# A change to a kernel

A Trainium2 kernel in Tile for eight cores. Each change is traced through the code before it is run; then its result is given, and at the end why.

## The reference

~~~python
import math
import jax, jax.numpy as jnp
from jax import lax
import numpy as np
D_MODEL = 1024
BATCH = 1
SEQ = 2048
DEPTH = 1
HEAD_DIM = 64
CONV_WIDTH = D_MODEL // 2
CONV_GROUPS = CONV_WIDTH // HEAD_DIM
CONV_K = 3
LRU_WIDTH = D_MODEL
LRU_HEADS = LRU_WIDTH // HEAD_DIM
LRU_CONV_K = 4
LRU_C = 8.0
MIX_WIDTH = CONV_WIDTH + LRU_WIDTH
IN_COLS = 3 * CONV_WIDTH + 2 * LRU_WIDTH
D_FF = 4 * D_MODEL
EPS = 1e-6
kernel_name = "hymba_style_shortconv_rglru_block"
def rmsnorm(x, g):
    xf = x.astype(jnp.float32)
    y = xf * lax.rsqrt(jnp.mean(xf * xf, axis=-1, keepdims=True) + EPS)
    return (y * g.astype(jnp.float32)).astype(x.dtype)
def causal_dwconv(x, w):
    k_len = w.shape[0]
    s = x.shape[1]
    xp = jnp.pad(x, ((0, 0), (k_len - 1, 0), (0, 0)))
    y = w[0] * xp[:, 0:s]
    for k in range(1, k_len):
        y = y + w[k] * xp[:, k:k + s]
    return y
def block_diag_linear(x, w, b):
    bt, s, _ = x.shape
    xh = x.reshape(bt, s, LRU_HEADS, HEAD_DIM)
    y = jnp.einsum('bshi,hij->bshj', xh, w).reshape(bt, s, LRU_WIDTH)
    return y + b
def rg_lru(x, w_a, b_a, w_x, b_x, lam):
    r = jax.nn.sigmoid(block_diag_linear(x, w_a, b_a).astype(jnp.float32))
    i = jax.nn.sigmoid(block_diag_linear(x, w_x, b_x).astype(jnp.float32))
    log_a = -LRU_C * r * jax.nn.softplus(-lam.astype(jnp.float32))
    a = jnp.exp(log_a)
    mult = jnp.sqrt(-jnp.expm1(2.0 * log_a))
    bx = mult * (i * x.astype(jnp.float32))
    def combine(lhs, rhs):
        a1, b1 = lhs
        a2, b2 = rhs
        return a1 * a2, a2 * b1 + b2
    _, h = lax.associative_scan(combine, (a, bx), axis=1)
    return h.astype(x.dtype)
def setup_float32(seed: int = 0) -> dict:
    key = jax.random.key(0)
    ks = jax.random.split(key, 20)
    L = DEPTH
    nrm = jax.random.normal
    x = nrm(ks[0], (BATCH, SEQ, D_MODEL), jnp.float32)
    norm_mix_g = 1.0 + 0.02 * nrm(ks[1], (L, D_MODEL), jnp.float32)
    w_in = nrm(ks[2], (L, D_MODEL, IN_COLS), jnp.float32) * D_MODEL ** -0.5
    conv_w = nrm(ks[3], (L, CONV_K, CONV_WIDTH), jnp.float32) * CONV_K ** -0.5
    rnn_conv_w = nrm(ks[4], (L, LRU_CONV_K, LRU_WIDTH), jnp.float32) * LRU_CONV_K ** -0.5
    rnn_conv_b = 0.01 * nrm(ks[5], (L, LRU_WIDTH), jnp.float32)
    w_a = nrm(ks[6], (L, LRU_HEADS, HEAD_DIM, HEAD_DIM), jnp.float32) * HEAD_DIM ** -0.5
    b_a = 0.01 * nrm(ks[7], (L, LRU_WIDTH), jnp.float32)
    w_x = nrm(ks[8], (L, LRU_HEADS, HEAD_DIM, HEAD_DIM), jnp.float32) * HEAD_DIM ** -0.5
    b_x = 0.01 * nrm(ks[9], (L, LRU_WIDTH), jnp.float32)
    a_c = jax.random.uniform(ks[10], (L, LRU_WIDTH), jnp.float32, 0.9, 0.999)
    s = a_c ** (1.0 / LRU_C)
    lru_lambda = jnp.log(s) - jnp.log1p(-s)
    g_norm_conv = 1.0 + 0.02 * nrm(ks[11], (L, CONV_WIDTH), jnp.float32)
    g_norm_rnn = 1.0 + 0.02 * nrm(ks[12], (L, LRU_WIDTH), jnp.float32)
    w_out = nrm(ks[13], (L, MIX_WIDTH, D_MODEL), jnp.float32) * MIX_WIDTH ** -0.5
    norm_mlp_g = 1.0 + 0.02 * nrm(ks[14], (L, D_MODEL), jnp.float32)
    w_mlp_in = nrm(ks[15], (L, D_MODEL, D_FF), jnp.float32) * D_MODEL ** -0.5
    w_mlp_out = nrm(ks[16], (L, D_FF, D_MODEL), jnp.float32) * D_FF ** -0.5
    final_norm_g = 1.0 + 0.02 * nrm(ks[17], (D_MODEL,), jnp.float32)
    return {"x": x, "norm_mix_g": norm_mix_g, "w_in": w_in, "conv_w": conv_w,
            "rnn_conv_w": rnn_conv_w, "rnn_conv_b": rnn_conv_b,
            "w_a": w_a, "b_a": b_a, "w_x": w_x, "b_x": b_x,
            "lru_lambda": lru_lambda, "g_norm_conv": g_norm_conv,
            "g_norm_rnn": g_norm_rnn, "w_out": w_out, "norm_mlp_g": norm_mlp_g,
            "w_mlp_in": w_mlp_in, "w_mlp_out": w_mlp_out,
            "final_norm_g": final_norm_g}
def reference_float32(x, norm_mix_g, w_in, conv_w, rnn_conv_w, rnn_conv_b, w_a, b_a,
              w_x, b_x, lru_lambda, g_norm_conv, g_norm_rnn, w_out,
              norm_mlp_g, w_mlp_in, w_mlp_out, final_norm_g):
    split_pts = [CONV_WIDTH, 2 * CONV_WIDTH, 3 * CONV_WIDTH,
                 3 * CONV_WIDTH + LRU_WIDTH]
    for l in range(DEPTH):
        h = rmsnorm(x, norm_mix_g[l])
        u = jnp.einsum('bsd,dc->bsc', h, w_in[l])
        gate_b, gate_c, v, x_r, g = jnp.split(u, split_pts, axis=-1)
        y_conv = gate_b * causal_dwconv(gate_c * v, conv_w[l])
        xr = causal_dwconv(x_r, rnn_conv_w[l]) + rnn_conv_b[l]
        y_rnn = rg_lru(xr, w_a[l], b_a[l], w_x[l], b_x[l], lru_lambda[l])
        y_rnn = y_rnn * jax.nn.gelu(g)
        y = jnp.concatenate([rmsnorm(y_conv, g_norm_conv[l]),
                             rmsnorm(y_rnn, g_norm_rnn[l])], axis=-1)
        x = x + jnp.einsum('bsc,cd->bsd', y, w_out[l])
        h = rmsnorm(x, norm_mlp_g[l])
        z = jnp.square(jax.nn.relu(jnp.einsum('bsd,df->bsf', h, w_mlp_in[l])))
        x = x + jnp.einsum('bsf,fd->bsd', z, w_mlp_out[l])
    return rmsnorm(x, final_norm_g)
_drawn_inputs = setup_float32
def setup_float32(seed=0):
    import zlib
    import numpy as np
    out = dict(_drawn_inputs(seed))
    spreads = {}
    factors = {'b_a': 28.086,
     'b_x': 21.869,
     'g_norm_conv': 82.129,
     'g_norm_rnn': 62.939,
     'norm_mlp_g': 13.776,
     'final_norm_g': 23.358}
    for name, (base, spread) in spreads.items():
        noise = np.random.default_rng([zlib.crc32(name.encode()), seed]).standard_normal(out[name].shape)
        drawn = base * np.exp(spread * noise) if base else spread * noise
        out[name] = __import__('jax').numpy.asarray(drawn.astype(out[name].dtype))
    for name, factor in factors.items():
        out[name] = (out[name] * factor).astype(out[name].dtype)
    return out
def setup_inputs():
    return {k: jnp.asarray(v).astype(jnp.bfloat16) for k, v in setup_float32(0).items()}
def reference(**inputs):
    out = reference_float32(**{k: v.astype(jnp.float32) for k, v in inputs.items()})
    return jax.tree.map(lambda v: v.astype(jnp.bfloat16), out)
~~~

## The kernel

This version passes the check below.

~~~python
from contextlib import ExitStack
import numpy as np
from concourse import bass, mybir
from concourse.libnrt import (
    PhysicalAddress,
    get_dma_mask_from_physical,
    logical_to_physical_core_id,
)
from concourse.masks import make_identity
F32 = mybir.dt.float32
F32R = mybir.dt.float32r
BF16 = mybir.dt.bfloat16
ACT = mybir.ActivationFunctionType
ALU = mybir.AluOpType
AX = mybir.AxisListType
ENG = mybir.EngineType
D = 1024
T = 256
H = 4
EPS = 1e-6
ALL = [list(range(8))]
LNEXP = "natural_log_exp_and_others"
def input_shard_spec():
    return {}
def _core_table():
    t = np.zeros((8, 128, 65), np.float32)
    for core in range(8):
        t[core, :, 64] = float(core > 0)
        for c in range(core):
            for i in range(8):
                t[core, c * 8 + i, i * 8 + 8 - core + c] = 1.0
    return t
def _send_plan(arm):
    rank = arm.logical % 8
    first = arm.logical - rank
    phys = [logical_to_physical_core_id(first + r, arm.node_id_4 & 1, trn_type="TRN2") for r in range(8)]
    assert phys[rank] % 128 == arm.pa.phys % 128
    masks = [get_dma_mask_from_physical(p, phys[0]) for p in phys]
    return rank, phys[0], [[e for e in range(16) if m >> e & 1] for m in masks]
def kernel(tc, ins, outs):
    nc = tc.nc
    x = ins["x"][0]
    out = outs[0][0]
    w_in = ins["w_in"][0].rearrange("(k p) c -> p k c", p=128)
    w_out = ins["w_out"][0].rearrange("(k p) c -> p k c", p=128)
    w_m1 = ins["w_mlp_in"][0].rearrange("(k p) c -> p k c", p=128)
    w_m2 = ins["w_mlp_out"][0].rearrange("(k p) c -> p k c", p=128)
    table = nc.inline_tensor(_core_table(), name="core_table")
    with (
        tc.sbuf_pool(name="wts", bufs=20) as wpool,
        tc.sbuf_pool(name="const", bufs=1) as cpool,
        tc.sbuf_pool(name="work", bufs=2) as pool,
        tc.psum_pool(name="ps", bufs=8) as pp,
        tc.manual_schedule(engines={ENG.PE, ENG.Activation, ENG.DVE}),
    ):
        def bank(name):
            return pp.tile([128, 512], F32, tag="ps", name=name)
        nc.scalar.preload_act_table_set(LNEXP)
        pid = nc.sync.partition_id()
        big = cpool.tile([128, 32, T], BF16, tag="big", name="big")
        bx, gg, yg, ycn, yc = big[:, 0:8, :], big[:, 8:16, :], big[:, 16:24, :], big[:, 24:28, :], big[:, 28:32, :]
        warm = big[:, 28:30, :].rearrange("p a t -> p (a t)")
        nc.vector.memset(warm, 0.0)
        prms = [cpool.tile([128, 128], BF16, name=f"prm{i}") for i in range(4)]
        for t in prms:
            nc.vector.memset(t[:], 0.0)
        xh = pool.tile([H, D], BF16, tag="o1", bufs=1, name="xh")
        xhs = cpool.tile([128, D // 32], BF16, name="xhs")
        xt = cpool.tile([128, 2, D], BF16, name="xt")
        for b in range(2):
            nc.sync.dma_start(out=xt[:, b, :], in_=x[bass.ds(pid * T + b * 128, 128), :])
        row = {}
        def load_prm(eng, key, ap, g, r):
            n = ap.shape[0] * ap.shape[1] // 128
            eng.dma_start(out=prms[g][r:r + n, :], in_=ap.rearrange("a (k p) -> (a k) p", p=128))
            row[key] = g * 128 + r
            return r + n
        apid = nc.scalar.partition_id()
        halo = x[bass.ds((apid * T + 2048 - H) % 2048, H), :]
        nc.scalar.dma_start(out=xh[:, :], in_=halo)
        nc.scalar.dma_start(out=xhs[:, :], in_=halo.rearrange("h (s f) -> (h s) f", f=D // 32))
        identf = cpool.tile([128, 128], F32, name="identf")
        make_identity(nc, identf[:])
        load_prm(nc.gpsimd, "g_mix", ins["norm_mix_g"], 0, 0)
        bd = {}
        wi = {}
        def load_in(c, hh):
            w = wpool.tile([128, 8, 256], BF16, tag="w", name=f"wi{c}{hh}")
            nc.sync.dma_start(out=w[:], in_=w_in[:, :, c * 512 + hh * 256:c * 512 + (hh + 1) * 256])
            return w
        wi[3, 0] = wpool.tile([128, 8, 256], BF16, tag="w", name="wi30")
        for k in (0, 4):
            nc.sync.dma_start(out=wi[3, 0][:, k:k + 4, :], in_=w_in[:, k:k + 4, 1536:1792])
        for key in ("w_a", "w_x"):
            bd[key] = cpool.tile([128, 8, 128], BF16, name="bd_" + key)
        r = 0
        for g, group in enumerate(((("rw", ins["rnn_conv_w"][0]), ("lam", ins["lru_lambda"]), ("rb", ins["rnn_conv_b"])),
                                   (("b_a", ins["b_a"]), ("b_x", ins["b_x"]), ("cw", ins["conv_w"][0])),
                                   (("g_nc", ins["g_norm_conv"]), ("g_nr", ins["g_norm_rnn"]), ("g_mlp", ins["norm_mlp_g"])))):
            r = 0
            for key, ap in group:
                r = load_prm(nc.gpsimd, key, ap, g + 1, r)
        for key in ("w_a", "w_x"):
            nc.vector.memset(bd[key][:], 0.0)
        def load_bd(key):
            src = ins[key][0].rearrange("(j two) i o -> two i j o", two=2)
            nc.sync.dma_start(out=bd[key][0:64, :, 0:64], in_=src[0])
            nc.sync.dma_start(out=bd[key][64:128, :, 64:128], in_=src[1])
        ctab = cpool.tile([128, 65], F32, name="ctab")
        nc.sync.dma_start(out=ctab[:, :], in_=table[bass.ds(pid, 1), :, :].rearrange("o p c -> (o p) c"))
        wi[1, 0] = load_in(1, 0)
        load_bd("w_a")
        load_bd("w_x")
        wi[3, 1] = load_in(3, 1)
        for c, hh in ((2, 0), (4, 0), (0, 0), (4, 1), (1, 1), (2, 1), (0, 1), (5, 0), (5, 1), (6, 0), (6, 1)):
            wi[c, hh] = load_in(c, hh)
        def load_rows(src, i, name):
            w = wpool.tile([128, 2, 1024], BF16, tag="w", name=name)
            nc.sync.dma_start(out=w[:], in_=src[:, 2 * i:2 * i + 2, :])
            return w
        wo = [load_rows(w_out, i, f"wo{i}") for i in range(6)]
        gfin = {}
        for parts, n in ((1, D), (2, 512), (4, 256)):
            gfin[parts] = cpool.tile([128, n], BF16, name=f"gfin{parts}")
            src = ins["final_norm_g"].rearrange("(h d) -> h d", h=parts)
            m = 128 // parts
            for h in range(parts):
                nc.sync.dma_start(out=gfin[parts][h * m:(h + 1) * m, :], in_=src[h:h + 1, :].broadcast_to([m, n]))
        held = {}
        w1 = []
        def load_w1(lo, hi):
            for i in range(lo, hi):
                w = wpool.tile([128, 8, 256], BF16, tag="w", name=f"w1_{i}")
                ld = nc.sync.dma_start(out=w[:], in_=w_m1[:, :, i * 256:(i + 1) * 256])
                if i == lo and lo:
                    tc.add_manual_dep(ld.ins, held["hin"].ins.name,
                                      mybir.DependencyInfo(mybir.DependencyClass.Sync, mybir.DependencyReason.DATA))
                w1.append(w)
        load_w1(0, 2)
        wps = bank("warm")
        def warm_up(n):
            for _ in range(n):
                nc.tensor.matmul(wps[:], lhsT=warm[:, 0:128], rhs=warm, start=True, stop=True)
        warm_up(8)
        ident = cpool.tile([128, 128], BF16, name="ident")
        nc.vector.tensor_copy(ident[:], identf[:])
        ones = cpool.tile([128, 128], BF16, name="ones")
        nc.vector.memset(ones[:], 1.0)
        epsc = cpool.tile([128, 1], F32, name="epsc")
        nc.vector.memset(epsc[:], EPS)
        ss = cpool.tile([128, 6], F32, name="ss")
        nc.vector.memset(ss[:], 0.0)
        onesf = cpool.tile([128, 128], F32R, name="onesf")
        nc.vector.tensor_copy(onesf[:], ones[:])
        segs = cpool.tile([128, H], F32, name="segs")
        nc.vector.tensor_reduce(segs[:], identf[:].rearrange("a (h s) -> a h s", h=H), axis=AX.X, op=ALU.add)
        pps = pp.tile([128, 4, 128], BF16, tag="ps", name="pps")
        par = cpool.tile([128, 4, 128], F32, name="par")
        def to_cols(g, copy=nc.vector.tensor_copy):
            nc.tensor.transpose(pps[:, g, :], prms[g][:], ident[:])
            copy(par[:, g, 0:(8, 48, 28, 20)[g]], pps[:, g, 0:(8, 48, 28, 20)[g]])
        def col(key, j):
            return cols(key, j, 1)
        def cols(key, j, n):
            g, r = divmod(row[key] + j, 128)
            return par[:, g, r:r + n]
        xps = [pp.tile([128, 2, 512], BF16, tag="ps", name=f"xps{i}") for i in range(4)]
        def turn_rows(b):
            for d in range(8):
                nc.tensor.transpose(xps[d // 2][:, d % 2, H + b * 128:H + (b + 1) * 128], xt[:, b, d * 128:(d + 1) * 128], ident[:])
        turn_rows(0)
        every = [cpool.tile([64, 128], F32, name=f"every{b}") for b in range(2)]
        pay = cpool.tile([128, 2, 2, 4], F32, name="pay")
        junk = pool.tile([128, D], BF16, name="junk", bufs=1)
        junkv = pool.tile([128, D], BF16, tag="ob1", name="junkv", bufs=1)
        dss = cpool.tile([128, H + T], F32R, tag="rc", name="dss")
        rsps = bank("rsps")
        def diag_sum(c0, n, which, src):
            nc.vector.tensor_scalar_mul(dss[:, c0:c0 + n], src, ss[:, which:which + 1])
        def squares(b):
            nc.scalar.activation(junk[:, 0:512], xt[:, b, 0:512], ACT.Square, accum_out=ss[:, b:b + 1])
            nc.vector.scalar_tensor_tensor(junkv[:, 512:D], xt[:, b, 512:D], 1.0, xt[:, b, 512:D], ALU.mult, ALU.mult, accum_out=ss[:, 3 + b:4 + b])
        for b in range(2):
            squares(b)
        to_cols(0, nc.scalar.copy)
        for d in range(8):
            nc.tensor.transpose(xps[d // 2][:, d % 2, 0:H], xh[:, d * 128:(d + 1) * 128], ident[0:H, 0:H])
        turn_rows(1)
        warm_up(2)
        nc.vector.scalar_tensor_tensor(junkv[:, 0:D // 32], xhs[:], 1.0, xhs[:], ALU.mult, ALU.mult, accum_out=ss[:, 5:6])
        diag_sum(0, H, 5, segs[:])
        for b in range(2):
            nc.vector.tensor_add(ss[:, b:b + 1], ss[:, b:b + 1], ss[:, 3 + b:4 + b])
            diag_sum(H + b * 128, 128, b, identf[:])
        prs = [bank(f"xrps{i}") for i in range(2)]
        def first_two(k):
            for i in range(2):
                nc.tensor.matmul(prs[i][:, 0:H + T], lhsT=wi[3, 0][:, k, i * 128:(i + 1) * 128], rhs=xTg[:, k, :],
                                 start=(k == 0), stop=(k == 7))
        xT = cpool.tile([128, 4, T], BF16, name="xT")
        hT = cpool.tile([128, 8, H + T], BF16, tag="e4", name="hT")
        xTg = cpool.tile([128, 8, H + T], BF16, tag="c4", name="xTg")
        rsb = cpool.tile([128, H + T], F32, tag="rstd", name="rsb")
        def turned(k):
            src = xps[k // 2][:, k % 2, 0:H + T]
            if k < 2:
                nc.scalar.activation(xTg[:, k, :], src, ACT.Copy, scale=col("g_mix", k))
            else:
                nc.vector.tensor_scalar_mul(xTg[:, k, :], src, col("g_mix", k))
        for k in range(2):
            turned(k)
            first_two(k)
        nc.tensor.matmul(rsps[:, 0:H + T], lhsT=onesf[:], rhs=dss[:], start=True, stop=True)
        for k in range(2, 8):
            turned(k)
            if k < 3:
                nc.scalar.copy(xT[:, 0:2, :], xps[0][:, :, H:H + T])
        nc.scalar.activation(rsb[:], rsps[:, 0:H + T], ACT.Ln, scale=1.0 / D, bias=epsc[:])
        nc.scalar.activation(rsb[:], rsb[:], ACT.Exp, scale=-0.5)
        def normed(eng, k, n=1):
            return eng.tensor_mul(hT[:, k:k + n, :], xTg[:, k:k + n, :], rsb[:].unsqueeze(1).broadcast_to([128, n, H + T]))
        for k in range(2, 8):
            if k == 4:
                to_cols(1)
            first_two(k)
        nc.vector.tensor_scalar_mul(rsb[:, 0:H], rsb[:, 0:H], ctab[:, 64:65])
        for k in (2, 4, 6):
            last = normed(nc.gpsimd, k, 2)
        normed(nc.vector, 0, 2)
        def small_tile(name, n=8):
            return cpool.tile([128, n], F32, name=name)
        sp4, nsp4, sab, w1p, wm1, lnw, small, neg = (
            small_tile(n) for n in ("sp4", "nsp4", "sab", "w1p", "wm1", "lnw", "small", "neg"))
        hba = small_tile("hba", 16)
        lam = cols("lam", 0, 8)
        rdg = big[:, 22:24, :].rearrange("p a (b t) -> p (a b) t", b=2)
        def tap_diagonal(k):
            nc.scalar.activation(rdg[:, k, :], ident[:], ACT.Copy, scale=col("rw", 8 * k))
        nc.scalar.activation(sab[:], lam, ACT.Abs)
        tap_diagonal(0)
        nc.scalar.activation(sab[:], sab[:], ACT.Exp, scale=-1.0)
        tap_diagonal(1)
        nc.scalar.activation(w1p[:], sab[:], ACT.Copy, bias=1.0)
        tap_diagonal(2)
        nc.scalar.activation(lnw[:], w1p[:], ACT.Ln)
        tap_diagonal(3)
        nc.scalar.copy(xT[:, 2:4, :], xps[1][:, :, H:H + T])
        nc.scalar.preload_act_table(ACT.Tanh)
        softplus = [
            lambda: nc.vector.tensor_scalar(wm1[:], w1p[:], -1.0, 1e-30, ALU.add, ALU.max),
            lambda: nc.vector.reciprocal(wm1[:], wm1[:]),
            lambda: nc.vector.tensor_scalar(neg[:], lam, -4.0, 0.0, ALU.mult, ALU.max),
            lambda: nc.vector.scalar_tensor_tensor(wm1[:], wm1[:], 4.0, sab[:], ALU.mult, ALU.mult),
            lambda: nc.vector.scalar_tensor_tensor(small[:], w1p[:], 1.0, sab[:], ALU.is_equal, ALU.mult),
            lambda: nc.vector.tensor_mul(sp4[:], lnw[:], wm1[:]),
            lambda: nc.vector.scalar_tensor_tensor(neg[:], small[:], 4.0, neg[:], ALU.mult, ALU.add),
            lambda: nc.vector.tensor_add(sp4[:], sp4[:], neg[:]),
            lambda: nc.vector.tensor_scalar_mul(nsp4[:], sp4[:], -1.0),
        ]
        def taps(dst, raw, lo, cols, bias):
            ts = [pool.tile([128, T], BF16, tag=f"tap{k}", name=f"tap{k}") for k in range(4)]
            for k in range(3):
                nc.vector.tensor_scalar_mul(ts[k][:], raw[:, lo + k:lo + k + T], cols[k])
            nc.vector.tensor_scalar(ts[3][:], raw[:, lo + 3:lo + 3 + T], cols[3], bias, ALU.mult, ALU.add)
            nc.vector.tensor_add(ts[1][:], ts[0][:], ts[1][:])
            nc.vector.tensor_add(ts[3][:], ts[2][:], ts[3][:])
            nc.vector.tensor_add(dst, ts[1][:], ts[3][:])
        xr = cpool.tile([128, 8, T], BF16, tag="d4", name="xr")
        raws = {}
        def first_raw(j):
            raws[j] = pool.tile([128, H + T], BF16, tag="raw", bufs=3, name="raw")
            nc.vector.tensor_mul(raws[j][:], prs[j][:, 0:H + T], rsb[:])
        def taps_r(j):
            taps(xr[:, j, :], raws[j], 1, [col("rw", 8 * k + j) for k in range(4)], col("rb", j))
        first_raw(0)
        softplus[0]()
        softplus[2]()
        first_raw(1)
        softplus[1]()
        def conv_first():
            rps = bank("rtaps")
            for k in range(4):
                nc.tensor.matmul(rps[:, 0:T], lhsT=rdg[:, k, :], rhs=raws[0][:, 1 + k:1 + k + T], start=(k == 0), stop=(k == 3))
            for op in softplus[3:5]:
                op()
            nc.vector.tensor_scalar(xr[:, 0, :], rps[:, 0:T], col("rb", 0), None, ALU.add)
            for op in softplus[5:]:
                op()
            taps_r(1)
        cdg = big[:, 16:22, :].rearrange("p a (b t) -> p (a b) t", b=2)
        def diagonals_dve(j):
            for i in range(3 * j, 3 * j + 3):
                nc.vector.tensor_scalar_mul(cdg[:, i, :], ident[:], col("cw", 4 * (i - 3 * j) + j))
        def cw3(j):
            return cols("cw", 0, 12).rearrange("p (k j) -> p k j", j=4)[:, :, j:j + 1]
        def diagonals(j):
            nc.gpsimd.tensor_mul(cdg[:, 3 * j:3 * j + 3, :], ident[:].unsqueeze(1).broadcast_to([128, 3, 128]),
                                 cw3(j).broadcast_to([128, 3, 128]))
        def products(j):
            held["prod", j] = big[:, 16 + 3 * (j % 2):19 + 3 * (j % 2), :]
            w = held["cv", j][:, 2:2 + T]
            win = bass.AP(w.tensor, w.offset, [list(w.ap[0]), [1, 3], [1, T]])
            nc.gpsimd.tensor_mul(held["prod", j], win, cw3(j).broadcast_to([128, 3, T]))
        def add_taps(j):
            pr = held["prod", j]
            nc.vector.tensor_add(yc[:, j, :], pr[:, 0, :], pr[:, 1, :])
            nc.vector.tensor_add(yc[:, j, :], yc[:, j, :], pr[:, 2, :])
            nc.vector.tensor_mul(yc[:, j, :], yc[:, j, :], held["pb", j][:, 0:T])
        def late_cols():
            to_cols(2)
            nc.scalar.mul(hba[:], cols("b_a", 0, 16), 0.5)
        def gemm_in(dst, colstart, lo, src=hT):
            c, o = divmod(colstart, 512)
            hh, o = divmod(o, 256)
            for k in range(8):
                nc.tensor.matmul(dst, lhsT=wi[c, hh][:, k, o:o + 128], rhs=src[:, k, lo:H + T],
                                 start=(k == 0), stop=(k == 7))
        tg = cpool.tile([128, 8, 2, T], BF16, tag="b8", name="tg")
        av = cpool.tile([128, 8, T], F32, tag="a8", name="av")
        m2 = cpool.tile([128, 8, T], BF16, tag="c4", name="m2")
        sta = cpool.tile([128, 8], F32, name="sta")
        y2 = cpool.tile([128, 4, T], BF16, name="y2")
        def tile_r(j):
            if j > 1:
                ps = bank("xrps")
                gemm_in(ps[:, 0:H + T], 1536 + j * 128, 0)
                raws[j] = pool.tile([128, H + T], BF16, tag="raw", bufs=3, name="raw")
                nc.scalar.copy(raws[j][:], ps[:, 0:H + T])
                taps_r(j)
        def gates(j):
            pg = bank("gps")
            nc.tensor.matmul(pg[:, 0:T], lhsT=bd["w_a"][:, j, :], rhs=xr[:, j, :], start=True, stop=True)
            nc.tensor.matmul(pg[:, T:2 * T], lhsT=bd["w_x"][:, j, :], rhs=xr[:, j, :], start=True, stop=True)
            nc.scalar.activation(tg[:, j, 0, :], pg[:, 0:T], ACT.Tanh, scale=0.5, bias=hba[:, j:j + 1], accum_out=sta[:, j:j + 1])
            nc.scalar.activation(tg[:, j, 1, :], pg[:, T:2 * T], ACT.Tanh, scale=0.5, bias=hba[:, 8 + j:9 + j])
            nc.scalar.activation(av[:, j, :], tg[:, j, 0, :], ACT.Exp, scale=nsp4[:, j:j + 1], bias=nsp4[:, j:j + 1])
            if j % 2 == 0:
                held["e2", j // 2] = pool.tile([128, 2, T], BF16, name="e2")
                held["tv", j // 2] = pool.tile([128, 2, T], BF16, name="tv")
            e2, tv = held["e2", j // 2], held["tv", j // 2]
            nc.scalar.activation(tv[:, j % 2, :], tg[:, j, 0, :], ACT.Tanh, scale=sp4[:, j:j + 1], bias=sp4[:, j:j + 1])
            if j < 6:
                nc.gpsimd.tensor_mul(e2[:, j % 2, :], av[:, j, :], av[:, j, :])
            nc.gpsimd.tensor_mul(bx[:, j, :], tg[:, j, 1, :], xr[:, j, :])
            held["bx", j] = nc.gpsimd.tensor_add(bx[:, j, :], bx[:, j, :], xr[:, j, :])
        def post2(j):
            if j == 7:
                nc.vector.tensor_mul(held["e2", j // 2][:], av[:, 6:8, :], av[:, 6:8, :])
            if j % 2:
                nc.vector.scalar_tensor_tensor(m2[:, j - 1:j + 1, :], held["e2", j // 2][:], 1.0, held["tv", j // 2][:], ALU.add, ALU.mult)
        def tile_c(j):
            pc = bank("pgc")
            gemm_in(pc[:, 0:H + T], 512 + j * 128, 0, xTg if j < 2 else hT)
            held["gc", j] = pool.tile([128, H + T], BF16, name="gc")
            if j < 2:
                nc.vector.tensor_mul(held["gc", j][:], pc[:, 0:H + T], rsb[:])
            else:
                nc.vector.tensor_copy(held["gc", j][:], pc[:, 0:H + T])
        def tile_v(j):
            pv = bank("pv")
            gemm_in(pv[:, 0:H + T], 1024 + j * 128, 0)
            cv = pool.tile([128, H + T], BF16, name="cv")
            nc.vector.tensor_mul(cv[:], held["gc", j][:], pv[:, 0:H + T])
            held["cv", j] = cv
        def tile_b(j):
            pb = bank("pgb")
            gemm_in(pb[:, 0:T], j * 128, H)
            if j in (0, 1):
                held["pb", j] = pb
                return
            for k in range(3):
                nc.tensor.matmul(pb[:, T:2 * T], lhsT=cdg[:, 3 * j + k, :], rhs=held["cv", j][:, 2 + k:2 + k + T],
                                 start=(k == 0), stop=(k == 2), skip_group_check=True)
            bs = pool.tile([128, T], BF16, name="bs")
            (nc.vector.tensor_copy if j == 3 else nc.scalar.copy)(bs[:], pb[:, 0:T])
            nc.vector.tensor_mul(yc[:, j, :], bs[:], pb[:, T:2 * T])
        def square_c(j):
            if j < 2:
                nc.vector.tensor_mul(y2[:, j, :], yc[:, j, :], yc[:, j, :])
            else:
                nc.scalar.activation(y2[:, j, :], yc[:, j, :], ACT.Square)
        def tile_g(j):
            if j % 2 == 0:
                held["pg", j // 2] = bank("pgg")
            o = (j % 2) * T
            gemm_in(held["pg", j // 2][:, o:o + T], 2560 + j * 128, H)
        def gelu(q):
            nc.scalar.activation(gg[:, 2 * q:2 * q + 2, :], held["pg", q][:].rearrange("p (a t) -> p a t", a=2), ACT.Gelu_apprx_tanh)
        rc = cpool.tile([128, T], F32, tag="rc", name="rc")
        def conv_norm():
            rcps = bank("rcps")
            for j in range(4):
                nc.tensor.matmul(rcps[:, 0:T], lhsT=ones[:], rhs=y2[:, j, :], start=(j == 0), stop=(j == 3))
            nc.scalar.activation(rc[:], rcps[:, 0:T], ACT.Ln, scale=1.0 / 512, bias=epsc[:])
            nc.scalar.activation(rc[:], rc[:], ACT.Exp, scale=-0.5)
            nc.scalar.preload_act_table(ACT.Gelu_apprx_tanh)
        def scale_conv():
            for j in range(4):
                nc.vector.scalar_tensor_tensor(ycn[:, j, :], yc[:, j, :], col("g_nc", j), rc[:], ALU.mult, ALU.mult)
        def last_gates():
            asum = cpool.tile([128, 8], F32, name="asum")
            nc.vector.scalar_tensor_tensor(asum[:], sta[:], float(T), sp4[:], ALU.add, ALU.mult)
            nc.scalar.activation(pay[:, :, 0, :], asum[:].rearrange("p (b k) -> p b k", b=2), ACT.Exp, scale=-1.0)
            nc.scalar.preload_act_table(ACT.Sqrt)
            post2(7)
        def roots(q):
            nc.scalar.activation(m2[:, 4 * q:4 * q + 4, :], m2[:, 4 * q:4 * q + 4, :], ACT.Sqrt, scale=0.25)
        def scan_two(j0):
            if j0 == 0:
                held["hl"] = cpool.tile([128, 8, T], F32, tag="b8", name="hl")
            hl = held["hl"]
            for j in (j0, j0 + 1):
                (nc.vector if j < 2 else nc.gpsimd).tensor_mul(bx[:, j, :], bx[:, j, :], m2[:, j, :])
            for j in (j0, j0 + 1):
                nc.vector.tensor_tensor_scan(hl[:, j, :], av[:, j, :], bx[:, j, :], 0.0, ALU.mult, ALU.add)
            if j0 % 4:
                nc.vector.tensor_copy(pay[:, j0 // 4, 1, :], hl[:, j0 - 2:j0 + 2, T - 1])
        cH = cpool.tile([128, 2, 32], F32, name="carS")
        ch_ = cpool.tile([128, 32], F32, name="carH")
        carries = ExitStack()
        def send_carry(b):
            cps = bank("cps")
            nc.tensor.transpose(cps[0:8, 0:128], pay[:, b].rearrange("p a k -> p (a k)"), identf[:])
            mine = cpool.tile([8, 128], F32, name=f"mine{b}")
            nc.vector.tensor_copy(mine[:], cps[0:8, 0:128])
            if b == 0:
                held["cc"] = carries.enter_context(tc.collective(replica_groups=ALL, shared_outs=[e[:] for e in every], sems=2))
            cc = held["cc"]
            held["inc", b] = cc.remote_dma_broadcast_einops(every[b][:], mine[:], remote_sem=cc.sems[b], repeat="R p f -> S (R p) f")
            if b:
                for i in range(2):
                    cc.wait_inc(cc.sems[i], held["inc", i], acquire=[every[i][:]])
                carries.close()
        def combine_carries(b):
            hin_ps = bank("hinps")
            nc.tensor.matmul(hin_ps[:, 0:64], lhsT=every[b][:], rhs=ctab[0:64, 0:64], start=True, stop=True)
            nc.vector.tensor_copy(ch_[:], hin_ps[:, 32:64])
            held["hin"] = nc.vector.tensor_tensor_scan(cH[:, b, :], hin_ps[:, 0:32], ch_[:], 0.0, ALU.mult, ALU.add)
        def rstd_bcast(ps, n, name):
            rb = cpool.tile([128, T], F32, tag="rstd", name=name)
            nc.scalar.activation(rb[:], ps, ACT.Ln, scale=1.0 / n, bias=epsc[:])
            nc.scalar.activation(rb[:], rb[:], ACT.Exp, scale=-0.5)
            return rb
        seq = "r0 r1 c0 c1 r2 r3 v0 r4 v1 r5 b0 r6 b1 r7 c2 c3 v2 v3 b2 b3 g0 g1 g2 g3 g4 g5 g6 g7".split()
        fn = {"r": tile_r, "c": tile_c, "v": tile_v, "b": tile_b, "g": tile_g}
        before, after = {}, {}
        for i, s in enumerate(seq):
            n = int(s[1])
            if s[0] == "r":
                after.setdefault({1: 5}.get(n, i + 3), []).append((gates, n))
                if n < 7:
                    before.setdefault({1: 8, 3: 12, 5: 16}.get(n, i + 5), []).insert(0, (post2, n))
            if s[0] == "b":
                late = {0: 10, 1: 13}.get(n)
                if late is not None:
                    after.setdefault(late, []).append((add_taps, n))
                after.setdefault(late or i, []).append((square_c, n))
            if s[0] == "g" and n % 2:
                after.setdefault(max(i, 22 + n // 2), []).append((gelu, n // 2))
        after.setdefault(5, []).append((to_cols, 3))
        after.setdefault(17, []).append((diagonals_dve, 3))
        after.setdefault(17, []).append((last_gates,))
        after.setdefault(18, []).insert(0, (roots, 0))
        after.setdefault(19, []).append((roots, 1))
        after.setdefault(20, []).append((nc.scalar.preload_act_table_set, LNEXP))
        for q in range(4):
            before.setdefault((20, 21, 22, 23)[q], []).append((scan_two, 2 * q))
        after.setdefault(21, []).insert(0, (conv_norm,))
        after.setdefault(23, []).append((send_carry, 0))
        before.setdefault(24, []).append((scale_conv,))
        after.setdefault(25, []).insert(0, (send_carry, 1))
        after.setdefault(2, []).append((late_cols,))
        before.setdefault(3, []).append((conv_first,))
        after.setdefault(6, []).append((products, 0))
        after.setdefault(8, []).append((products, 1))
        after.setdefault(14, []).append((diagonals, 2))
        for i, s in enumerate(seq):
            for f, *n in before.get(i, []):
                f(*n)
            fn[s[0]](int(s[1]))
            for f, *n in after.get(i, []):
                f(*n)
        nc.scalar.preload_act_table_set(LNEXP)
        x2b = cpool.tile([128, 8, T], BF16, tag="e4", name="x2b")
        xc = cpool.tile([128, 8, T], BF16, name="xc")
        def conv_half(ps, d, first, resid):
            ds_ = slice(d * 128, (d + 1) * 128)
            if resid:
                for b in range(2):
                    nc.tensor.matmul(ps[:, b * 128:(b + 1) * 128], lhsT=xt[:, b, ds_], rhs=ident[:], start=(b == 0 and first), stop=False,
                                     skip_group_check=True)
            for k in range(4):
                nc.tensor.matmul(ps[:, 0:T], lhsT=wo[k // 2][:, k % 2, ds_], rhs=ycn[:, k, :], start=(k == 0 and not resid), stop=(k == 3),
                                 skip_group_check=True)
        yq = {}
        def recur(j):
            hs = pool.tile([128, T], BF16, bufs=3, name="hs")
            nc.vector.tensor_tensor_scan(hs[:], av[:, j, :], bx[:, j, :], cH[:, j // 4, 8 * (j % 4) + 7:8 * (j % 4) + 8], ALU.mult, ALU.add)
            yy = pool.tile([128, T], BF16, tag=f"tap{j % 4}", name="yy")
            nc.vector.tensor_mul(yy[:], hs[:], gg[:, j, :])
            held["yy", j] = yy
            if j == 7:
                square(j)
            nc.scalar.activation(yg[:, j, :], yy[:], ACT.Copy, scale=col("g_nr", j))
        def square(j):
            yy = held["yy", j]
            yq[j] = pool.tile([128, T], BF16, bufs=5, name="yq")
            if j >= 6:
                nc.scalar.activation(yq[j][:], yy[:], ACT.Square)
                return
            nc.gpsimd.tensor_mul(yq[j][:], yy[:], yy[:])
            if j % 2:
                nc.gpsimd.tensor_add(yq[j][:], yq[j][:], yq[j - 1][:])
        for d in range(8):
            ps = bank("wops")
            conv_half(ps, d, True, d > 3)
            if d < 4:
                nc.vector.tensor_add(xc[:, d, :], ps[:, 0:T], xT[:, d, :])
            else:
                nc.scalar.copy(xc[:, d, :], ps[:, 0:T])
            if d == 0:
                combine_carries(0)
            if d in (1, 3):
                recur(d // 2)
            if d == 4:
                combine_carries(1)
        load_w1(2, 16)
        w2 = [load_rows(w_m2, i, f"w2_{i}") for i in range(16)]
        accs = [bank(f"acc{i}") for i in range(4)]
        rrps = bank("rrps")
        def sums(j):
            nc.tensor.matmul(rrps[:, 0:T], lhsT=ones[:], rhs=yq[j][:], start=(j == 1), stop=(j == 7))
        sums_at = {(3, 2): 1, (4, 4): 3, (5, 2): 5, (5, 3): 6, (5, 5): 7}
        square(0)
        square(1)
        def rnn_half(j, lo, hi):
            for d in range(lo, hi):
                nc.tensor.matmul(accs[d // 2][:, (d % 2) * T:(d % 2 + 1) * T],
                                 lhsT=wo[2 + j // 2][:, j % 2, d * 128:(d + 1) * 128], rhs=yg[:, j, :],
                                 start=(j == 0 and d % 2 == 0), stop=(j == 7), skip_group_check=True)
                if (j, d) in sums_at:
                    sums(sums_at[j, d])
        for j in range(6):
            recur(j + 2)
            if j < 5:
                square(j + 2)
            if j < 4:
                nc.scalar.activation(x2b[:, j, :], xc[:, j, :], ACT.Copy, scale=col("g_mlp", j))
            rnn_half(j, 0, 8)
        rnn_half(6, 0, 4)
        rnn_half(7, 0, 2)
        rnn_half(6, 4, 8)
        rnn_half(7, 2, 8)
        rr = rstd_bcast(rrps[:, 0:T], 1024, "rr")
        for j in range(4, 8):
            nc.scalar.activation(x2b[:, j, :], xc[:, j, :], ACT.Copy, scale=col("g_mlp", j))
        x2g = cpool.tile([128, 8, T], BF16, tag="d4", name="x2g")
        def gated(dst, d, scale):
            acc = accs[d // 2][:, (d % 2) * T:(d % 2 + 1) * T]
            if scale is None:
                nc.vector.tensor_mul(dst, rr[:], acc)
            else:
                nc.vector.scalar_tensor_tensor(dst, acc, scale, rr[:], ALU.mult, ALU.mult)
        for d in range(9):
            if d < 8:
                gated(x2g[:, d, :], d, col("g_mlp", d))
            if d != 1:
                e = max(d - 1, 0)
                nc.vector.tensor_add(x2g[:, e, :], x2g[:, e, :], x2b[:, e, :])
        for d in range(8):
            gated(x2b[:, d, :], d, None)
            nc.vector.tensor_add(x2b[:, d, :], x2b[:, d, :], xc[:, d, :])
        zs = [cpool.tile([128, 16, T], BF16, tag=t, name="z" + t) for t in ("a8", "b8")]
        def z(f):
            return zs[f // 16][:, f % 16, :]
        def m1(ps, f, k, **kw):
            i = f % 2
            nc.tensor.matmul(ps[:, i * T:(i + 1) * T], lhsT=w1[f // 2][:, k, i * 128:(i + 1) * 128], rhs=x2g[:, k, :], **kw)
        def relu2(ps, f):
            rl = pool.tile([128, 2, T], BF16, tag="e2", name="rl")
            nc.scalar.activation(rl[:], ps[:].rearrange("p (a t) -> p a t", a=2), ACT.Relu)
            nc.vector.tensor_mul(zs[f // 16][:, f % 16:f % 16 + 2, :], rl[:], rl[:])
        NF = 6
        pss = [bank(f"m1a{i}") for i in range(NF // 2)]
        for k in range(8):
            for f in range(NF):
                m1(pss[f // 2], f, k, start=(k == 0 and f % 2 == 0), stop=(k == 7), skip_group_check=True)
        for f in range(0, NF, 2):
            relu2(pss[f // 2], f)
        blocks = [(0, 128, 1), (128, 64, 2), (192, 32, 4), (224, 32, 4)]
        x2t = [cpool.tile([128, D], BF16, tag="c4", name="x2t0")]
        x2t += [cpool.tile([128, D // p], BF16, name=f"x2t{i}") for i, (_, _, p) in enumerate(blocks) if 0 < i < 3]
        s2 = cpool.tile([128, 3], F32, name="s2")
        s2r = cpool.tile([128, 2], F32R, name="s2r")
        r2 = cpool.tile([128, 3], F32, name="r2")
        comb, combr = {}, {}
        def tokens(i):
            t0, m, p = blocks[i]
            n = D // p
            if p == 1:
                ps = pp.tile([128, D], BF16, tag="ps", name="x2ps")
                for d in range(8):
                    nc.tensor.transpose(ps[:, d * 128:(d + 1) * 128], x2b[:, d, t0:t0 + m], ident[:])
            else:
                ps = bank("x2q")
                for d in range(n // 128):
                    for h in range(p):
                        nc.tensor.matmul(ps[h * m:(h + 1) * m, d * 128:(d + 1) * 128],
                                         lhsT=x2b[:, h * n // 128 + d, t0:t0 + m], rhs=ident[:], start=True, stop=True)
                if p not in comb:
                    comb[p] = cpool.tile([128, p, m], F32, name=f"comb{p}")
                    nc.vector.tensor_reduce(comb[p][:, 0, :], identf[:].rearrange("a (h t) -> a t h", h=p), axis=AX.X, op=ALU.add)
                    for h in range(1, p):
                        nc.vector.tensor_copy(comb[p][:, h, :], comb[p][:, 0, :])
                    combr[p] = cpool.tile([128, p, m], F32R, name=f"combr{p}")
                    nc.vector.tensor_copy(combr[p][:], comb[p][:])
            nc.vector.tensor_copy(x2t[i][:], ps[:, 0:n])
            with nc.allow_low_precision(reason="piece sums enter one matmul as float32r"):
                nc.scalar.activation(junk[:, 0:n], x2t[i][:], ACT.Square, accum_out=s2r[:, i - 1:i] if i else s2[:, 0:1])
        LAST = blocks[-1][0]
        r2l = cpool.tile([128, T - LAST], F32, name="r2l")
        sq = cpool.tile([128, 8, T - LAST], BF16, name="sq")
        def square_last():
            nc.vector.tensor_mul(sq[:], x2b[:, :, LAST:T], x2b[:, :, LAST:T])
        def sum_last():
            ps = bank("sqps")
            for d in range(8):
                nc.tensor.matmul(ps[:, 0:T - LAST], lhsT=ones[:], rhs=sq[:, d, :], start=(d == 0), stop=(d == 7))
            nc.vector.tensor_scalar(r2l[:], ps[:, 0:T - LAST], 1.0 / D, EPS, ALU.mult, ALU.add)
            nc.vector.reciprocal(r2l[:], r2l[:])
        def over_pieces(ps, p, v):
            nc.tensor.matmul(ps, lhsT=combr[p][:].rearrange("a h t -> a (h t)"), rhs=v, start=True, stop=True)
        for f in range(NF, 32, 2):
            ps = bank("m1ps")
            for i in range(2):
                for k in range(8):
                    m1(ps, f + i, k, start=(k == 0), stop=(k == 7))
            relu2(ps, f)
            if f in (10, 12, 14):
                tokens((f - 10) // 2)
            if f == 16:
                square_last()
            if f == 20:
                sum_last()
            if f == 22:
                ps = bank("s2ps")
                over_pieces(ps[:, 0:1], 2, s2r[:, 0:1])
                over_pieces(ps[:, 1:2], 4, s2r[:, 1:2])
                nc.vector.tensor_copy(s2[:, 1:3], ps[:, 0:2])
                nc.vector.tensor_scalar(r2[:], s2[:], 1.0 / D, EPS, ALU.mult, ALU.add)
                nc.vector.reciprocal(r2[:], r2[:])
        zl = [zs[i][:, :, LAST:T] for i in range(2)]
        for i in range(2):
            nc.vector.tensor_mul(zl[i], zl[i], r2l[:].unsqueeze(1).broadcast_to([128, 16, T - LAST]))
        gat0 = wpool.tile([128, 8, D], BF16, tag="gat0", bufs=1, name="gat0")
        gats = cpool.tile([128, 8, D], BF16, tag="big", name="gats")
        gat = [gat0[:], gats[64:128], gats[0:32], gats[32:64]]
        with tc.collective(replica_groups=ALL, shared_outs=gat, sems=4) as cc:
            def ship(i, ob):
                t0, m, p = blocks[i]
                rows = out.rearrange("(r t) d -> r t d", r=8)[:, t0:t0 + m]
                for arm in tc.SwitchCoreId([ENG.Pool], n=512):
                    rank, dst, masks = _send_plan(arm)
                    pa = PhysicalAddress.from_phys(dst)
                    if rank == 0:
                        cc.wait_entry_barrier(synchronizes=[gat[i]])
                        cc.wait_inc(cc.sems[i], sum(len(e) for e in masks[1:]), acquire=[gat[i]])
                    elif p == 1:
                        cc.remote_dma(gat[i][:, rank, :], ob[:], remote_sem=cc.sems[i], pid=pa.pnc, routing_id=pa.rid,
                                      dma_engine_mask=sum(1 << e for e in masks[rank]))
                    else:
                        n = len(masks[rank]) // p
                        cc.remote_dma_fused([
                            bass.RemoteDMATransfer(
                                dma_engine_mask=sum(1 << e for e in masks[rank][h * n:(h + 1) * n]),
                                srcs=[ob[h * m:(h + 1) * m, :]],
                                dsts=[bass.Dst(gat[i][:, rank, h * D // p:(h + 1) * D // p],
                                               rid=pa.rid, pnc=pa.pnc, write_sem=cc.sems[i].sem)],
                                alu_op=bass.HOSTGEN_ALU_COPY)
                            for h in range(p)])
                with tc.If(pid == 0):
                    nc.sync.dma_start(out=rows[0].rearrange("t (h d) -> h t d", h=p), in_=ob[:])
                    nc.sync.dma_start(out=rows[1:8].rearrange("r t d -> t r d"), in_=gat[i][:, 1:8, :])
            def finish(i, o, so):
                p = blocks[i][2]
                rf = pool.tile([128, 1], F32, name="rf")
                if p > 1:
                    pq = bank("pq")
                    over_pieces(pq[:, 0:1], p, so[:])
                    so = pq
                nc.scalar.activation(rf[:], so[:, 0:1], ACT.Ln, scale=1.0 / D, bias=epsc[:])
                nc.scalar.activation(rf[:], rf[:], ACT.Exp, scale=-0.5)
                ob = pool.tile([128, D // p], BF16, tag=f"ob{p}", bufs=1 if p == 1 else 2, name="ob")
                if i < len(blocks) - 1:
                    nc.vector.scalar_tensor_tensor(ob[:], o[:], rf[:], gfin[p][:], ALU.mult, ALU.mult)
                else:
                    n = D // p // 2
                    nc.scalar.activation(ob[:, 0:n], o[:, 0:n], ACT.Copy, scale=rf[:])
                    nc.vector.tensor_scalar_mul(ob[:, n:], o[:, n:], rf[:])
                ship(i, ob)
            pending = None
            for bi, (t0, m, p) in enumerate(blocks):
                n = min(D // p, 512)
                groups = D // p // n
                if bi < 3:
                    o = pool.tile([128, D // p], F32, tag={1: "o1", 2: "yv", 4: "hl"}[p], bufs=1 if p == 1 else 2, name="o")
                so = pool.tile([128, 2], F32 if p == 1 else F32R, tag=f"so{p}", name="so")
                for g in range(groups):
                    ps = bank("m2ps")
                    gs = slice(g * n, (g + 1) * n)
                    last = bi == len(blocks) - 1
                    if last:
                        for h in range(p):
                            for d in range(n // 128):
                                nc.tensor.matmul(ps[h * m:(h + 1) * m, d * 128:(d + 1) * 128], lhsT=x2b[:, h * n // 128 + d, t0:t0 + m],
                                                 rhs=ident[:], start=(d == 0), stop=False, skip_group_check=True)
                    for f in range(32):
                        for h in range(p):
                            nc.tensor.matmul(ps[h * m:(h + 1) * m, 0:n], lhsT=z(f)[:, t0:t0 + m],
                                             rhs=w2[f // 2][:, f % 2, h * n + g * n:h * n + (g + 1) * n],
                                             start=(f == 0 and not last), stop=(f == 31), skip_group_check=last)
                        if f == 16 and pending is not None:
                            finish(*pending)
                            pending = None
                    if last:
                        o = ps[:, 0:n]
                    else:
                        nc.vector.scalar_tensor_tensor(o[:, gs], ps[:, 0:n], r2[:, bi:bi + 1], x2t[bi][:, gs], ALU.mult, ALU.add)
                    with nc.allow_low_precision(reason="piece sums enter one matmul as float32r"):
                        nc.scalar.activation(junk[:, gs], o[:, gs], ACT.Square, accum_out=so[:, g:g + 1])
                    if last:
                        og = pool.tile([128, n], F32, tag="e2", name="og")
                        nc.vector.tensor_mul(og[:], ps[:, 0:n], gfin[p][:])
                        o = og
                if groups > 1:
                    nc.vector.tensor_add(so[:, 0:1], so[:, 0:1], so[:, 1:2])
                pending = (bi, o, so[:, 0:1])
            finish(*pending)
~~~

## The check

Each version is built for the chip and then run in the instruction-level simulator with its race detector on. The run must end, and the outputs must be finite and agree with the reference within bounds. A version can fail by a data race, a semaphore race, a deadlock, NaN or inf, wrong values, a read of memory that it has not written, or a refusal by the build. The simulator fills memory that was never written with NaN and refuses most reads of bytes that still belong to an earlier tile. Tile gives a tile its slot at its first write; tiles of one tag take their slots in the order in which the code first writes them, while other ready work may be reordered; a deadlock over slots is found when the kernel is built.

## Change 1, to the kernel above

~~~diff
--- before.py
+++ after.py
@@ -288,24 +288,17 @@
                 op()
             taps_r(1)
         cdg = big[:, 16:22, :].rearrange("p a (b t) -> p (a b) t", b=2)
-        def diagonals_dve(j):
-            for i in range(3 * j, 3 * j + 3):
-                nc.vector.tensor_scalar_mul(cdg[:, i, :], ident[:], col("cw", 4 * (i - 3 * j) + j))
-        def cw3(j):
-            return cols("cw", 0, 12).rearrange("p (k j) -> p k j", j=4)[:, :, j:j + 1]
-        def diagonals(j):
-            nc.gpsimd.tensor_mul(cdg[:, 3 * j:3 * j + 3, :], ident[:].unsqueeze(1).broadcast_to([128, 3, 128]),
-                                 cw3(j).broadcast_to([128, 3, 128]))
-        def products(j):
-            held["prod", j] = big[:, 16 + 3 * (j % 2):19 + 3 * (j % 2), :]
-            w = held["cv", j][:, 2:2 + T]
-            win = bass.AP(w.tensor, w.offset, [list(w.ap[0]), [1, 3], [1, T]])
-            nc.gpsimd.tensor_mul(held["prod", j], win, cw3(j).broadcast_to([128, 3, T]))
-        def add_taps(j):
-            pr = held["prod", j]
-            nc.vector.tensor_add(yc[:, j, :], pr[:, 0, :], pr[:, 1, :])
-            nc.vector.tensor_add(yc[:, j, :], yc[:, j, :], pr[:, 2, :])
-            nc.vector.tensor_mul(yc[:, j, :], yc[:, j, :], held["pb", j][:, 0:T])
+        def diagonals(j, prev):
+            with tc.issue_after(prev.ins):
+                w = cols("cw", 0, 12).rearrange("p (k j) -> p k j", j=4)[:, :, j:j + 1]
+                nc.gpsimd.tensor_mul(cdg[:, 3 * j:3 * j + 3, :], ident[:].unsqueeze(1).broadcast_to([128, 3, 128]),
+                                     w.broadcast_to([128, 3, 128]))
+        def taps_c(j):
+            ts = [pool.tile([128, T], BF16, tag=f"tap{k}", name=f"ctap{k}") for k in range(2)]
+            for k, t in enumerate((ts[0][:], ts[1][:], yc[:, j, :])):
+                nc.vector.tensor_scalar_mul(t, held["cv", j][:, 2 + k:2 + k + T], col("cw", 4 * k + j))
+            nc.vector.tensor_add(ts[1][:], ts[0][:], ts[1][:])
+            nc.vector.tensor_add(yc[:, j, :], ts[1][:], yc[:, j, :])
         def late_cols():
             to_cols(2)
             nc.scalar.mul(hba[:], cols("b_a", 0, 16), 0.5)
@@ -365,18 +358,18 @@
         def tile_b(j):
             pb = bank("pgb")
             gemm_in(pb[:, 0:T], j * 128, H)
-            if j in (0, 1):
-                held["pb", j] = pb
+            if j in (0,):
+                nc.vector.tensor_mul(yc[:, j, :], yc[:, j, :], pb[:, 0:T])
                 return
             for k in range(3):
                 nc.tensor.matmul(pb[:, T:2 * T], lhsT=cdg[:, 3 * j + k, :], rhs=held["cv", j][:, 2 + k:2 + k + T],
                                  start=(k == 0), stop=(k == 2), skip_group_check=True)
             bs = pool.tile([128, T], BF16, name="bs")
-            (nc.vector.tensor_copy if j == 3 else nc.scalar.copy)(bs[:], pb[:, 0:T])
+            nc.scalar.copy(bs[:], pb[:, 0:T])
             nc.vector.tensor_mul(yc[:, j, :], bs[:], pb[:, T:2 * T])
         def square_c(j):
             if j < 2:
-                nc.vector.tensor_mul(y2[:, j, :], yc[:, j, :], yc[:, j, :])
+                nc.gpsimd.tensor_mul(y2[:, j, :], yc[:, j, :], yc[:, j, :])
             else:
                 nc.scalar.activation(y2[:, j, :], yc[:, j, :], ACT.Square)
         def tile_g(j):
@@ -451,14 +444,13 @@
                 if n < 7:
                     before.setdefault({1: 8, 3: 12, 5: 16}.get(n, i + 5), []).insert(0, (post2, n))
             if s[0] == "b":
-                late = {0: 10, 1: 13}.get(n)
-                if late is not None:
-                    after.setdefault(late, []).append((add_taps, n))
-                after.setdefault(late or i, []).append((square_c, n))
+                after.setdefault(i, []).append((square_c, n))
             if s[0] == "g" and n % 2:
                 after.setdefault(max(i, 22 + n // 2), []).append((gelu, n // 2))
         after.setdefault(5, []).append((to_cols, 3))
-        after.setdefault(17, []).append((diagonals_dve, 3))
+        after.setdefault(8, []).append((lambda: diagonals(1, held["bx", 2]),))
+        after.setdefault(14, []).append((lambda: diagonals(2, held["bx", 5]),))
+        after.setdefault(16, []).append((lambda: diagonals(3, held["bx", 6]),))
         after.setdefault(17, []).append((last_gates,))
         after.setdefault(18, []).insert(0, (roots, 0))
         after.setdefault(19, []).append((roots, 1))
@@ -471,9 +463,7 @@
         after.setdefault(25, []).insert(0, (send_carry, 1))
         after.setdefault(2, []).append((late_cols,))
         before.setdefault(3, []).append((conv_first,))
-        after.setdefault(6, []).append((products, 0))
-        after.setdefault(8, []).append((products, 1))
-        after.setdefault(14, []).append((diagonals, 2))
+        after.setdefault(7, []).append((taps_c, 0))
         for i, s in enumerate(seq):
             for f, *n in before.get(i, []):
                 f(*n)
~~~

### Trace

1. The hunks, in order.
   - Hunk 1 removes `diagonals_dve`, `cw3`, `products` and `add_taps`. It adds `diagonals(j, prev)` on GpSimd under `tc.issue_after`, and `taps_c(j)` on VectorE using tags `tap0` and `tap1`, with `yc` as the third product.
   - Hunk 2: `tile_b` takes the early return only for j=0 and multiplies `yc` by `pb` at once. For j=1 it now runs the three `cdg` matmuls into `pb[:, T:2*T]`. The `bs` copy is always on ScalarE. `square_c` for j<2 moves to GpSimd.
   - Hunk 3: `square_c` is hooked at the b tile's own index. `diagonals` 1, 2 and 3 are hooked after 8, 14 and 16.
   - Hunk 4: the `products` hooks and the old `diagonals` hook go; `taps_c` 0 is hooked after 7.

2. Names and indices. `seq` numbers as r0=0, r1=1, c0=2, c1=3, r2=4, r3=5, v0=6, r4=7, v1=8, r5=9, b0=10, r6=11, b1=12, r7=13, c2=14, c3=15, v2=16, v3=17, b2=18, b3=19, g0=20. Do the lambdas find their keys? `held["bx", j]` is set inside `gates(j)`, hooked at i+3 apart from r1.
   - gates(2) runs after 7, and its key is read after 8.
   - gates(5) runs after 12, read after 14.
   - gates(6) runs after 14, read after 16.

   The loop `for f, *n` calls a one-element tuple's lambda with no arguments. `prev.ins` is the same attribute as `held["hin"].ins`. No printed line still refers to `cw3`, `products`, `add_taps`, `diagonals_dve` or `held["pb", j]`, so nothing is left undefined.

3. `taps_c(0)` inputs. It reads `held["cv", 0][:, 2 + k:2 + k + T]`, written by `tile_v(0)` at index 6, one index earlier and on the same VectorE order. The columns for k=0, 1 and 2 are 2..257, 3..258 and 4..259, inside H+T=260. Token t uses column t+2+k, which is token t-2+k after the H=4 offset, as the reference's width-3 causal filter wants. The weights `col("cw", 4 * k)` sit in group 2 at rows 16, 20 and 24. `late_cols` after 2 copies 28 columns, so all are present. The additions give ts0+ts1, then plus the k=2 product held in `yc`: all three taps are counted once.

4. Does the `yc[:, 0, :]` write clobber anything? It is `big` row 28, which aliases `warm` rows 28 and 29. The last reader of `warm` is `warm_up(2)`, far earlier in PE order, and Tile tracks that write-after-read on the tile. Nothing re-reads `warm`. Row 29 is next written by b1's multiply, also later.

5. Slots of `tap0` and `tap1`, two each. `taps` takes one per call, and every write and read of these tiles up to the main loop's end is on VectorE. `taps_c` first-writes ts[0], then ts[1], in the written order and uses both in the following additions. r4 at 7 precedes it and r5 at 9 follows. Each earlier tile's last reader is an earlier VectorE instruction, so no slot waits on something behind it. The shape [128, 256] BF16 matches the tag, hence no growth.

6. `tile_b(0)`: `yc` times `pb[:, 0:T]` on VectorE has one PSUM input and one SBUF input, which the Trainium skill's PSUM page allows (at most one tensor input from PSUM). Ordering against `taps_c` is by Tile's tracked read-after-write; both are on VectorE with 7 before 10. The bank is released right there rather than held over to a later hook.

7. `tile_b(1)` and its diagonals. `cdg` has 12 blocks of 128 in `big` rows 16..21. j=1 fills blocks 3..5, j=2 blocks 6..8, j=3 blocks 9..11; the top ends at 1536 elements, row 22 exclusive. `rdg` occupies rows 22 and 23, so `conv_first`'s diagonals are not touched. `yg` rows 16..23 are written only in `recur`, after the loop, and wait for the PE reads. Are all blocks read written first? b1 at 12 reads 3..5 (written after 8), b2 at 18 reads 6..8 (after 14), b3 at 19 reads 9..11 (after 16). Block 0..2 has no writer, and j=0 returns before reading it. The window is `held["cv", 1]`, from v1 at 8.

8. PSUM bits in b1's bank. `gemm_in` finishes columns 0..255, then k=0 with `start=True` clears the bank's bits and not its data. No later matmul accumulates into 0..255, so the sum stands. Columns 256..511 overwrite at k=0 and add at k=1 and 2. Could ScalarE's `bs` copy collide with the PE's tap matmuls in that bank? Tile serializes two engines on one bank within a tensor, and the copy follows the matmuls in the code. VectorE's multiply reads `bs`, so it comes after the copy. The result is y_conv for channel block 1.

9. Buffers around it. `cv` has two slots: cv2 at 16 needs cv0, last read by `taps_c` after 7; cv3 at 17 needs cv1, last read by b1's matmuls at 12. `bs` gets a third tile: b3's needs b1's, last read by VectorE at 12. Both are freed by earlier instructions. Banks under tag `ps` live no longer than before for b0 and b1.

10. Can the manual orders and the Pool edge make a cycle? PE at 12 waits for `diagonals(1)`, which waits for the bx2 addition; that needs `tg` and `xr` of j=2, from PE and ScalarE work after 7. Pool's `e2` write for gates(4) needs the slot of e2 tile 0, released by post2(1) before 8. `diagonals(2)` follows bx5, whose gates run after 12; ScalarE there has passed the `bs` copy of b1, whose chain ended at bx2. `diagonals(3)` follows bx6, gates after 14, needed at 19. Every edge points backwards in trace order, so an order exists; Pool itself is outside `manual_schedule`, and cannot place ahead something that depends on PE work not yet ordered.

11. Legality of GpSimd work. `diagonals` reads `ident` and a column of `par` with broadcasts and writes `cdg`; `square_c` reads `yc` and writes `y2`. All are SBUF, none PSUM. The column view is [128, 3, 1] with step 4 from `cols("cw", 0, 12)`, giving tap k at 4k+j. The NoSync edge orders issue only; no data passes between bx and `cdg`, so nothing needs more. PE's reads of `cdg` and of `y2` (in `conv_norm` after 21) have Tile's tracked waits. Cross-core staleness on Pool does not arise, each lane staying in its own partition.

12. Squares and the norm. `square_c(0)` runs after 10, behind the multiply of index 10; `square_c(1)` after 12, behind b1's multiply; 2 and 3 after 18 and 19 on ScalarE. All four `y2` slices exist before 21. On ScalarE at 19, the b3 copy precedes `square_c(3)`, which waits for VectorE's multiply, itself needing only that copy.

13. Weighing. No fault surfaced in order, slots, bits or arithmetic. The riskiest new access is the PE's read of `cdg` blocks 3..5 in b1, closed by the hook of `diagonals(1, held["bx", 2])` after 8 against b1 at 12. What remains is the unseen behaviour of `issue_after` inside the scheduler. The forecast is a pass.

Verdict before the run: it passes the check (chance of passing: 90 in 100).

### Result

The version passed the check.

## Why change 1 passed

A near version gave wrong values:

~~~text
AssertionError: relative error 2.583013e-01 > 2e-2
assert 0.25830130257930106 < 0.02
~~~

From that version to this one (the hunks that bear on the fault; 2 others are left out):

~~~diff
--- before.py
+++ after.py
@@ -289,22 +289,15 @@
             taps_r(1)
         cdg = big[:, 16:22, :].rearrange("p a (b t) -> p (a b) t", b=2)
-        def diagonals_dve(j):
-            for i in range(3 * j, 3 * j + 3):
-                nc.vector.tensor_scalar_mul(cdg[:, i, :], ident[:], col("cw", 4 * (i - 3 * j) + j))
-        def cw3(j):
-            return cols("cw", 0, 12).rearrange("p (k j) -> p k j", j=4)[:, :, j:j + 1]
-        def diagonals(j):
-            nc.gpsimd.tensor_mul(cdg[:, 3 * j:3 * j + 3, :], ident[:].unsqueeze(1).broadcast_to([128, 3, 128]),
-                                 cw3(j).broadcast_to([128, 3, 128]))
-        def products(j):
-            held["prod", j] = big[:, 16 + 3 * (j % 2):19 + 3 * (j % 2), :]
-            w = held["cv", j][:, 2:2 + T]
-            win = bass.AP(w.tensor, w.offset, [list(w.ap[0]), [1, 3], [1, T]])
-            nc.gpsimd.tensor_mul(held["prod", j], win, cw3(j).broadcast_to([128, 3, T]))
-        def add_taps(j):
-            pr = held["prod", j]
-            nc.vector.tensor_add(yc[:, j, :], pr[:, 0, :], pr[:, 1, :])
-            nc.vector.tensor_add(yc[:, j, :], yc[:, j, :], pr[:, 2, :])
-            nc.vector.tensor_mul(yc[:, j, :], yc[:, j, :], held["pb", j][:, 0:T])
+        def diagonals(j, prev):
+            with tc.issue_after(prev.ins):
+                w = cols("cw", 0, 12).rearrange("p (k j) -> p k j", j=4)[:, :, j:j + 1]
+                nc.gpsimd.tensor_mul(cdg[:, 3 * j:3 * j + 3, :], ident[:].unsqueeze(1).broadcast_to([128, 3, 128]),
+                                     w.broadcast_to([128, 3, 128]))
+        def taps_c(j):
+            ts = [pool.tile([128, T], BF16, tag=f"tap{k}", name=f"ctap{k}") for k in range(2)]
+            for k, t in enumerate((ts[0][:], ts[1][:], yc[:, j, :])):
+                nc.vector.tensor_scalar_mul(t, held["cv", j][:, 2 + k:2 + k + T], col("cw", 4 * k + j))
+            nc.vector.tensor_add(ts[1][:], ts[0][:], ts[1][:])
+            nc.vector.tensor_add(yc[:, j, :], ts[1][:], yc[:, j, :])
         def late_cols():
             to_cols(2)
@@ -452,12 +445,11 @@
                     before.setdefault({1: 8, 3: 12, 5: 16}.get(n, i + 5), []).insert(0, (post2, n))
             if s[0] == "b":
-                late = {0: 11}.get(n)
-                if late is not None:
-                    after.setdefault(late, []).append((add_taps, n))
-                after.setdefault(late or i, []).append((square_c, n))
+                after.setdefault(i, []).append((square_c, n))
             if s[0] == "g" and n % 2:
                 after.setdefault(max(i, 22 + n // 2), []).append((gelu, n // 2))
         after.setdefault(5, []).append((to_cols, 3))
-        after.setdefault(17, []).append((diagonals_dve, 3))
+        after.setdefault(8, []).append((lambda: diagonals(1, held["bx", 2]),))
+        after.setdefault(14, []).append((lambda: diagonals(2, held["bx", 5]),))
+        after.setdefault(16, []).append((lambda: diagonals(3, held["bx", 6]),))
         after.setdefault(17, []).append((last_gates,))
         after.setdefault(18, []).insert(0, (roots, 0))
@@ -472,7 +464,5 @@
         after.setdefault(2, []).append((late_cols,))
         before.setdefault(3, []).append((conv_first,))
-        after.setdefault(6, []).append((products, 0))
-        after.setdefault(8, []).append((diagonals, 1))
-        after.setdefault(14, []).append((diagonals, 2))
+        after.setdefault(7, []).append((taps_c, 0))
         for i, s in enumerate(seq):
             for f, *n in before.get(i, []):
~~~

The place most easily broken is the memory that `cdg` shares. `cdg` is `big[:, 16:22, :]` cut into blocks of 128, so `diagonals(1)` fills blocks 3 to 5: the second half of row 17 and all of row 18.

The near version hooked `(products, 0)` after 6, which put block 0's three tap products in rows 16 to 18. It hooked `(diagonals, 1)` after 8 and ran `add_taps` only after 11, by `late = {0: 11}.get(n)`. The diagonals therefore replaced half of tap 1's products and all of tap 2's before `pr[:, 1, :]` and `pr[:, 2, :]` were read. All of them are views of one tile, so ordering by code order, which Tile enforces, makes this overwrite certain. The values stay finite and no race is reported; the message gives only a relative error of 2.583013e-01, and the code pins the cause.

The new version writes the products to `ts[0][:], ts[1][:], yc[:, j, :]`, outside `big` rows 16 to 21, so `diagonals` meets no product.

The kernel before the change held products in rows 16 to 21 too, but had no `diagonals(1)`. Its `diagonals(2)`, blocks 6 to 8 in rows 19 and 20, came after 14, behind `add_taps` of j=1 after 13.

The overwrite follows from instruction order, so a chip would likely suffer it as well; not run.

The trace in hindsight. The forecast was right. Steps 3, 5 and 7 decided it: the products go to `tap0`, `tap1` and `yc`, and `cdg` blocks 3 to 5 have one writer before b1 reads them at 12. Step 7 tested those rows against `rdg` and `yg`; it did not mention that the removed products had used rows 16 to 21, the overlap that broke the near version.

One detail of step 10 is false: `xr` of j=2 is written by VectorE's `taps_r(2)` at index 4, not by PE and ScalarE work after 7; only `tg` of j=2 comes from there. That write is earlier still, so the order the step argues for stands.

Step 10's order and step 13 rested on how `issue_after` behaves inside the scheduler. The pass settles that the build finds an order and that the simulator reports no race here; it settles nothing about a chip.

To carry over. When a scratch view is laid over another view of one tile, convert both to the same rows and check that the last read of the first comes, in code order, before the first write of the second; Tile's ordering preserves the code's sequence and will not save data overwritten too early.
